# A change to a kernel

A Trainium2 kernel in Tile. Each change is traced through the code before it is run; then its result is given, and at the end why.

## The inputs

From the reference program:

~~~python
D_MODEL = 1024
BATCH = 1
SEQ = 256
DEPTH = 2
N_MIXERS = 2
N_POOL_GROUPS = 4
POOL_GROUP = D_MODEL // N_POOL_GROUPS
POOL_WINDOWS = (2, 4, 8, 16)
N_HEADS = 16
QK_NOPE = 64
QK_ROPE = 32
V_HEAD = 64
Q_LORA = D_MODEL // 4
KV_LORA = D_MODEL // 8
ROPE_THETA = 10000.0
D_FF = 11 * D_MODEL // 4
Q_BLOCK = 128
EPS = 1e-6
N_MOD = 9
N_POOL_LAYERS = (DEPTH + 1) // 2
N_MLA_LAYERS = DEPTH // 2
ATTN_SCALE = (QK_NOPE + QK_ROPE) ** -0.5
DEPTH_2 = 1
N_HEADS_A = 8
N_KV_HEADS_A = 2
HEAD_DIM_A = 64
IDX_HEADS = 8
IDX_DIM = 64
TOPK_MAX = 256
CONV_CH = 512
CONV_WIDTH = 31
N_MEM = 256
MEM_HEADS = 4
MEM_HEAD_DIM = 128
N_BRANCHES = 3
N_GROUPS = 4
EXPERTS_PER_GROUP = 8
N_EXPERTS = N_GROUPS * EXPERTS_PER_GROUP
TOP_K_INNER = 2
D_FF_EXPERT = 256
IN_COLS = sum(SPLIT_SIZES)
_drawn_inputs = setup_inputs
def setup_inputs(seed=0):
    out = dict(first_inputs(seed))
    for name, value in second_inputs(seed + 1).items():
        if name != "x":
            out[name + "_2"] = value
    return out
def setup_inputs(seed=0):
    import zlib
    import numpy as np
    out = dict(_drawn_inputs(seed))
    spreads = {}
    factors = {'pool_b': 2.883,
     'mla_q_norm': 4.269,
     'g_mix_2': 3.305,
     'b_gate_2': 8.0,
     'g_qa_2': 8.0,
     'g_ka_2': 8.0,
     'g_idx_k_2': 5.437,
     'conv_b_2': 8.0,
     'ln_g_2': 15.05,
     'ln_b_2': 37.712,
     'g_mem_2': 8.0,
     'g_qm_2': 8.0,
     'g_km_2': 8.0,
     'b_rg_2': 64.0,
     'b_re_2': 58.167,
     'g_ffn_2': 7.681}
    for name, (base, spread) in spreads.items():
        noise = np.random.default_rng([zlib.crc32(name.encode()), seed]).standard_normal(out[name].shape)
        drawn = base * np.exp(spread * noise) if base else spread * noise
        out[name] = __import__('jax').numpy.asarray(drawn.astype(out[name].dtype))
    for name, factor in factors.items():
        out[name] = (out[name] * factor).astype(out[name].dtype)
    return out
~~~

## The kernel

This version passes the check below. Parts that the changes do not touch are left out, as marked.

~~~python
from contextlib import ExitStack, contextmanager
import numpy as np
import concourse.bacc as bacc
import concourse.bass as bass
import concourse.tile as tile
from concourse import mybir
from concourse.bass_utils import run_bass_kernel_spmd
F32 = mybir.dt.float32
F32R = mybir.dt.float32r
AF = mybir.ActivationFunctionType
OP = mybir.AluOpType
AX = mybir.AxisListType
PSUM = bass.MemoryType.PSUM
S = 256
D = 1024
# ... lines 16 to 18 left out
N_EXP = 32
SLOTS = 64
# ... lines 21 to 26 left out
WARM = 2, 2, 4, 2
MAN = {mybir.EngineType.PE, mybir.EngineType.SP}
UNIT = 1024
# ... lines 30 to 97 left out
def pool_window():
# ... lines 99 to 101 left out
    for g, w in enumerate(WINDOWS):
        lo, hi = np.clip(t - w // 2, 0, S), np.clip(t + w // 2, 0, S)
# ... lines 104 to 187 left out
def col_array(a):
    out = []
    for name, w in COLS:
        out.append(np.reshape(a[name], (w, 128)).T)
# ... lines 192 to 194 left out
CONSTS = [("ident", 128), ("o1024", 128), ("ones", 128), ("mhalf", 32), ("o512", 128),
          ("rope32", 64), ("rope64", 128), ("causal", 512), ("half", 2), ("quarter", 4),
          ("before", 128), ("fold", 128), ("iota", 64), ("iota8", 8), ("slot", 1)]
BIG = 3e38
GONE = -3.3e38
NEG = -1e30
# ... lines 201 to 211 left out
def const_array():
# ... lines 213 to 215 left out
    causal = np.where(q[None, :] <= q[:, None], BIG, -BIG).astype(np.float32)
    rows = lambda v: np.broadcast_to(np.asarray(v, np.float32).reshape(1, -1), (128, np.size(v)))
    c = {
        "ident": np.eye(128, dtype=np.float32),
# ... lines 220 to 227 left out
        "causal": causal.reshape(2, 128, S).transpose(1, 0, 2).reshape(128, 512),
# ... lines 229 to 232 left out
        "quarter": (i[:, None] // 32 == np.arange(4)),
    }
    return np.ascontiguousarray(np.concatenate([c[n] for n, _ in CONSTS], 1).astype(np.float32))
class Feed:
    def __init__(self, b, stream, blocks, raw_bufs, unit_bufs):
# ... lines 238 to 245 stand in the diff
        self.taken = []
        self.slot_of = {}
        self.left = [len(blk) for blk in blocks]
        self.loaded = 0
        for _ in range(min(self.R, len(blocks))):
            self.load()
    def load(self):
        i = self.loaded
        if i < len(self.blocks):
            n = len(self.blocks[i]) * UNIT
# ... lines 256 to 261 left out
    def src(self, k):
        i, q, _ = self.units[k]
        assert i < self.loaded
        return self.raw[i % self.R][:, q * UNIT:(q + 1) * UNIT]
    def can(self):
# ... lines 267 to 270 left out
        return i < self.loaded and (not needs_place(u) or bool(self.open))
# ... lines 272 to 277 left out
    def start_now(self):
        k = self.started
        u = self.units[k][2]
        if needs_place(u):
            s = self.slot_of[k] = self.open.pop(0)
            if u[0] != "mem":
                self.nc.scalar.copy(self.hi[s], self.src(k))
        self.started += 1
    def end_now(self):
# ... lines 287 to 290 left out
        elif u[0] == "mem":
            self.b.mem_unit(k, self.src(k))
        elif needs_place(u):
            s = self.slot_of[k]
            self.nc.vector.tensor_sub(self.lo[s], self.src(k), self.hi[s].bitcast(F32))
# ... lines 296 to 307 left out
    def until(self, u):
        k = self.place[u]
# ... lines 310 to 314 left out
    def place(self):
# ... lines 316 to 318 left out
    def take(self, u, hold=False):
        k = self.until(u)
        s = self.slot_of[k]
        if not hold:
            self.taken.append(s)
        return self.hi[s], self.lo[s]
    def free(self, n=1):
        self.open += self.taken[:n]
        del self.taken[:n]
    def whole(self, u):
        k = self.until(u)
# ... lines 330 to 342 stand in the diff
COMMON = ("sqa", "sq", "sqh", "z", "diag", "ry", "gc", "shc", "scc", "rc", "rce")
class Build:
    def __init__(self, tc, ins, keep, psum):
        self.tc, self.nc, self.ins, self.keep = tc, tc.nc, ins, keep
        banks = [psum.tile([128, 512], F32, name=f"bank{i}") for i in range(8)]
        self.F, self.Y = banks[:4], banks[4:]
        self.co, ncol = col_offsets()
        self.cols = keep.tile([128, ncol], F32, name="cols")
        self.ko, ncon = const_offsets()
        self.last = self.ko["before"]
        self.con = keep.tile([128, self.last], F32, name="con")
# ... lines 354 to 357 left out
        self.rows = keep.tile([128, nrow], F32, name="rows")
        self.x = keep.tile([128, KT, S], F32, name="x")
        self.early = self.ko["mhalf"] + 32
        self.gate = []
        self.rings = {}
    pt_bufs = rope_bufs = 2
    share = False
    def first_loads(self, pool):
        nc, c, n = self.nc, self.ins["c"], self.early
        self.mod = [pool.tile([128, 72], F32, name=f"mod{l}") for l in range(2)]
        self.sc = pool.tile([128, D], F32, name="sc")
        nc.scalar.dma_start(self.sc, bass.AP(tensor=c.tensor, offset=c.offset, ap=[[0, 128], [1, D]]))
# ... lines 370 to 373 left out
        nc.scalar.activation(self.sc, self.sc, AF.Silu)
# ... lines 375 to 381 left out
    def streams(self, pool):
        self.stream = lambda name, dtype: pool.tile([128, KT, 258], dtype, name=name, tag=name)
        self.hh, self.hl = self.stream("hh", F32R), self.stream("hl", F32R)
        self.r = pool.tile([128, S], F32, name="r")
        for h in (self.hh, self.hl):
# ... lines 387 to 393 left out
    def const(self, name):
        o, n = self.ko[name], dict(CONSTS)[name]
        if o >= self.last:
            return self.con2[:, o - self.last:o - self.last + n]
        return self.con[:, o:o + n]
    @contextmanager
    def behind(self):
        with ExitStack() as st:
            for i in self.gate:
# ... lines 403 to 405 left out
    def phase(self, name):
        old = self.tmp
        with self.tc.tile_pool(name=name, bufs=1) as self.tmp:
            yield
        self.tmp = old
    def t(self, name, shape, dtype=F32, bufs=2, tag=None):
        if name in self.rings:
            self.rings[name].append(self.rings[name].pop(0))
            return self.rings[name][-1]
        pool = self.base if name in COMMON else self.tmp
        kw = {} if tag is None else {"tag": tag}
        return pool.tile([128] + list(shape), dtype, name=name, bufs=bufs, **kw)
    def ada_unit(self, u, raw):
        _, l, t = u
        self.nc.vector.scalar_tensor_tensor(raw, raw, 1.0, self.sc, op0=OP.mult, op1=OP.mult,
                                            accum_out=self.mod[l][:, t:t + 1])
# ... lines 422 to 457 left out
    def spread_cols(self, rc, bank, out=None):
        nc = self.nc
        d = self.t("diag", [2, 128], bufs=1)
        nc.vector.tensor_scalar(d[:, 0], self.const("ident"), rc[:, 0:1], None, op0=OP.mult)
# ... lines 462 to 466 left out
    def squares(self, pairs, added=3):
# ... lines 468 to 482 left out
    def mm3(self, out, w, x, start, stop):
        nc = self.nc
        for i, (a, b) in enumerate(((w[0], x[0]), (w[1], x[0]), (w[0], x[1]))):
            nc.tensor.matmul(out, a, b, start=start and i == 0, stop=stop and i == 2,
                             skip_group_check=True)
    def split(self, hi, lo, src):
        self.nc.scalar.copy(hi, src)
        self.nc.vector.tensor_sub(lo, src, hi.bitcast(F32))
    def split_scaled(self, hi, lo, src, scale):
        a = self.nc.scalar.activation(hi, src, AF.Copy, scale=scale)
        return a, self.nc.vector.scalar_tensor_tensor(lo, src, scale, hi.bitcast(F32), op0=OP.mult, op1=OP.subtract)
    def pair(self, name, shape, src, bufs=2):
        hi, lo = self.t(name + "h", shape, F32R, bufs), self.t(name + "l", shape, F32R, bufs)
        self.split(hi, lo, src)
        return hi, lo
# ... lines 498 to 501 left out
    def normal(self, k, sh, sca):
        nc = self.nc
        z = self.t("z", [S], bufs=self.rope_bufs)
        hi, lo = self.h_at(k)
# ... lines 506 to 508 left out
        nc.scalar.activation(hi, z, AF.Identity, bias=sh[:, k:k + 1])
# ... lines 510 to 520 left out
    def post(self, y2, g, sca, fill=(), gated=True):
        nc = self.nc
        self.gate = []
        fill = fill or (lambda: self.warm(WARM[0], self.F[3]), lambda: self.warm(WARM[1], self.F[2]))
# ... lines 525 to 533 left out
        def lo_part(k):
            hi, lo = self.h_at(k)
# ... lines 536 to 558 left out
    def ffn(self, l, s, pre=None):
        nc, f, F, Y = self.nc, self.feed, self.F, self.Y
        w, act = {}, {}
        def bank(j):
# ... lines 563 to 665 left out
    def pool(self):
        nc, f, F, Y = self.nc, self.feed, self.F, self.Y
        tok = [slice(0, 128), slice(128, 256)]
        A, G = (F[0], F[1]), ((F[2], F[3]), (Y[0], Y[1]))
        pw = [f.take(("pw", q)) for q in range(2)]
        at = lambda ps, g: ps[g // 2][:, (g % 2) * S:(g % 2 + 1) * S]
        for kt in range(KT):
# ... lines 673 to 679 left out
        for q in range(2):
            nc.scalar.copy(sw[:, q], A[q])
        rc = self.rstd_cols(self.squares(self.xs), Y[2], "o1024")
        gs = [(self.t(f"ps{t}h", [2, 512], F32R, 1), self.t(f"ps{t}l", [2, 512], F32R, 1)) for t in range(2)]
        for q in range(2):
            for t in range(2):
                v = self.t("pg", [512], bufs=2)
                nc.vector.scalar_tensor_tensor(v, G[t][q], rc[:, t:t + 1], sw[:, q], op0=OP.mult, op1=OP.add)
                self.split(gs[t][0][:, q], gs[t][1][:, q], v)
# ... lines 689 to 694 left out
        for g in range(4):
            ps = (Y[3], F[0], F[1], Y[2])[g]
            for d in range(2):
                for t in range(2):
                    for i in range(2):
                        c = (g % 2) * S + d * 128
                        nc.tensor.matmul(ps[:, d * S:(d + 1) * S], gs[t][i][:, g // 2, c:c + 128],
                                         pm[t][:, g * S:(g + 1) * S], start=d == 0 and t == 0 and i == 0,
                                         stop=t == 1 and i == 1, skip_group_check=True)
# ... lines 704 to 706 left out
            for d in range(2):
                k = 2 * g + d
                nc.scalar.activation(y[:, k], m[:, d], AF.Identity, bias=bs[:, k:k + 1],
                                     scale=self.col("pool_scale", k))
        f.free(2)
        return y
    def transposed(self, out, src):
        self.nc.tensor.transpose(out, src, self.const("ident"))
    def rope(self, out, src, table, t, heads, half):
        nc = self.nc
        tab = self.const(table).rearrange("p (c t h) -> p c t h", c=2, t=2)
# ... lines 718 to 720 left out
        for c, (u, v), op in ((0, (x1, x2), OP.subtract), (1, (x2, x1), OP.add)):
# ... lines 722 to 726 left out
    def softmax(self, src, scale=None, cols=None):
        nc = self.nc
        mx, nb, sm, rs = (self.t("sm" + c, [2], bufs=3) for c in "mbsr")
        nc.vector.tensor_reduce(mx, src, axis=AX.X, op=OP.max)
        p = self.t("smp", [2, S], bufs=self.pt_bufs)
        if cols is None:
            nc.vector.tensor_scalar(nb, mx, -scale, None, op0=OP.mult)
        else:
            nc.vector.scalar_tensor_tensor(nb, mx, -1.0, cols, op0=OP.mult, op1=OP.mult)
        for b in range(2):
            nc.scalar.activation(p[:, b], src[:, b], AF.Exp, bias=nb[:, b:b + 1],
                                 scale=scale if cols is None else cols[:, b:b + 1], accum_out=sm[:, b:b + 1])
        nc.vector.reciprocal(rs, sm)
        nc.vector.tensor_scalar(p[:, 0], p[:, 0], rs[:, 0:1], None, op0=OP.mult)
        if self.share:
            nc.scalar.activation(p[:, 1], p[:, 1], AF.Copy, scale=rs[:, 1:2])
        else:
            nc.vector.tensor_scalar(p[:, 1], p[:, 1], rs[:, 1:2], None, op0=OP.mult)
        return p
    def by_key(self, p, bank):
        pt = bank.rearrange("p (a b) -> p a b", a=2)
# ... lines 748 to 754 stand in the diff
    def mla_shift(self):
        def piece(n):
            for q in (2 * n, 2 * n + 1):
                w = self.feed.take(("li", q), True)
                for k in (2 * q, 2 * q + 1):
                    c = slice((k % 2) * 416, (k % 2 + 1) * 416)
                    self.mm3(self.F[0][:, :416], self.shift_at(k), (w[0][:, c], w[1][:, c]), k == 0, k == KT - 1)
        return lambda: piece(0), lambda: piece(1)
    def mla(self):
        nc, f, F, Y = self.nc, self.feed, self.F, self.Y
        tok = [slice(0, 128), slice(128, 256)]
        parts = self.squares(self.xs, 2)
        for k in range(KT):
            w = f.held(("li", k // 2))
            rhs = tuple(p[:, (k % 2) * 416:(k % 2 + 1) * 416] for p in w)
            for out, x in ((F[1], self.h_at(k, tok[0])), (F[2], self.h_at(k, tok[1]))):
                self.mm3(out[:, :416], x, rhs, k == 0, k == KT - 1)
# ... lines 772 to 775 left out
        two = lambda name, shape: tuple(self.t(name + c, shape, F32R, 1) for c in "hl")
        cqT, kvT, krT = two("cqT", [2, S]), two("kvT", [S]), self.t("krT", [S], F32R, 1)
# ... lines 778 to 780 left out
        nc.scalar.copy(sw, F[0][:, :416])
        for c in (slice(0, 256), slice(256, 416)):
            for t in range(2):
                nc.vector.scalar_tensor_tensor(lat[:, t, c], F[1 + t][:, c], rc[:, t:t + 1], sw[:, c],
                                               op0=OP.mult, op1=OP.add)
# ... lines 786 to 788 left out
        for c in range(2):
            self.split_scaled(cqT[0][:, c], cqT[1][:, c], Y[0][:, c * S:(c + 1) * S], self.col("mla_q_norm", c))
        ss = self.t("lss", [2, 2], bufs=1)
        jk = self.t("ljk", [S], bufs=1)
        for i, (c, n) in enumerate(((slice(256, 384), 128), (slice(0, 256), 256))):
            for t in range(2):
                nc.scalar.activation(jk[:, :n], lat[:, t, c], AF.Square, scale=float(n) ** -0.5,
# ... lines 796 to 799 left out
        for t in range(2):
            for k in range(2):
                c = slice(k * 512, (k + 1) * 512)
                self.mm3(Y[2 + t], (cqT[0][:, k, tok[t]], cqT[1][:, k, tok[t]]), (w[0][:, c], w[1][:, c]),
# ... lines 804 to 810 left out
        for t in range(2):
# ... lines 812 to 815 left out
            self.split(k2[:, t, :, 0], k2[:, t, :, 1], twice)
        for t in range(2):
            self.transposed(Y[1][:, tok[t]], kv[:, t])
        self.split(*kvT, Y[1][:, :S])
# ... lines 820 to 857 left out
    def attend_stages(self, kv, cqT, kvT, krT, qr, rq):
        b, nc, f = self, self.nc, self.feed
        F, Y = self.F, self.Y
# ... lines 861 to 864 left out
        qn, ql, q2, qt, p, pt = {}, {}, {}, {}, {}, {}
        of = lambda w, h: tuple(a[:, (h % 8) * 128:(h % 8 + 1) * 128] for a in w[h // 8])
        class Stages:
# ... lines 868 to 893 left out
            def scores(self, h):
                ps, q = S2[h % 2], ql[h // 2]
                for t in range(2):
                    out = ps[:, t * S:(t + 1) * S]
                    b.mm3(out, (q[0][:, h % 2, tok[t]], q[1][:, h % 2, tok[t]]), kvT, t == 0, False)
                    nc.tensor.matmul(out, qt[h // 2][:, h % 2, tok[t]], krT, start=False, stop=True,
                                     skip_group_check=True)
# ... lines 901 to 933 left out
    def whole_tile(self, ps, unit, x, start=True):
        w, done = self.feed.whole(unit)
        for k in range(KT):
            self.nc.tensor.matmul(ps, w[:, k * 128:(k + 1) * 128], x[:, k], start=start and k == 0, stop=k == KT - 1,
                                  skip_group_check=True)
        done()
    def feature_tile(self, ps, unit, x):
        w = self.feed.take(unit)
        for k in range(KT):
            c = slice(k * 128, (k + 1) * 128)
            self.mm3(ps, (w[0][:, c], w[1][:, c]), x[k], k == 0, k == KT - 1)
        self.feed.free()
    def mem_unit(self, k, src):
        nc, u = self.nc, self.feed.units[k][2]
        s = self.feed.slot_of[k]
        hi, lo = self.feed.hi[s], self.feed.lo[s]
        for i in range(4):
            c = slice(i * S, (i + 1) * S)
            self.split_scaled(hi[:, c], lo[:, c], src[:, c], self.col("g_mem_2", 4 * u[1] + i))
        src = src.rearrange("p (k t) -> p k t", k=4)
        for i in (0, 2):
            first = u[1] == 0 and i == 0
            sq = self.memsq if first else self.msq
            nc.scalar.activation(sq, src[:, i:i + 2], AF.Square)
            if not first:
                nc.vector.tensor_add(self.memsq, self.memsq, sq)
    def mem_products(self, name, banks):
        f = self.feed
        m = [f.take(("mem", q), True) for q in range(2)]
        at = lambda k, t: tuple(p[:, (k % 4) * S + t * 128:(k % 4) * S + (t + 1) * 128] for p in m[k // 4])
        def part(q):
            w = f.take((name, q))
            for i in range(2):
                k = 2 * q + i
                c = slice(i * 512, (i + 1) * 512)
                for t in range(2):
                    self.mm3(banks[t], at(k, t), (w[0][:, c], w[1][:, c]), k == 0, k == KT - 1)
# ... lines 971 to 973 left out
    def tokens(self, banks, name, units, n, per, between=None):
        f = self.feed
        for q in range(units):
            w = f.take((name, q))
            for i in range(min(per, KT - per * q)):
                k = per * q + i
                c = slice(i * n, (i + 1) * n)
                for t in range(2):
                    self.mm3(banks[t][:, :n], self.h_at(k, slice(t * 128, (t + 1) * 128)), (w[0][:, c], w[1][:, c]),
# ... lines 983 to 987 left out
    def head_scale(self, src, heads, dim, name):
        nc = self.nc
        ss = self.t(name + "s", [2, heads], bufs=1)
        for t in range(2):
            sq = self.t("smp", [2, S], bufs=self.pt_bufs).rearrange("p a b -> p (a b)")[:, :heads * dim]
            nc.scalar.activation(sq, src[:, t], AF.Square, scale=float(dim) ** -0.5)
            nc.vector.tensor_reduce(ss[:, t], sq.rearrange("p (h d) -> p h d", h=heads), axis=AX.X, op=OP.add)
        r = self.rsqrt(ss.rearrange("p a b -> p (a b)"), 2 * heads, name)
        return r.rearrange("p (a b) -> p a b", a=2)
    def turn_tiles(self, dst, src, banks):
        for q in range(2):
# ... lines 999 to 1002 left out
            self.split(dst[0][:, 2 * q:2 * q + 2].rearrange("p a b -> p (a b)"),
                       dst[1][:, 2 * q:2 * q + 2].rearrange("p a b -> p (a b)"), banks[q])
    def mixer(self, rc, rcm):
        nc, f, F, Y = self.nc, self.feed, self.F, self.Y
        tok = [slice(0, 128), slice(128, 256)]
        two = lambda name, shape, tag=None: tuple(
            self.base.tile([128] + shape, F32R, name=name + c, bufs=1, tag=(tag or name) + c) for c in "hl")
        wide = lambda name, tag: self.base.tile([128, KT * S], F32, name=name, bufs=1, tag=tag)
# ... lines 1011 to 1033 stand in the diff
                self.whole_tile(ps, ("gt", k), xn)
            else:
                self.feature_tile(ps, ("gt", k), xp)
            nc.scalar.activation(self.gates[:, k % 8], ps, AF.Tanh, scale=0.5, bias=hb[:, k:k + 1])
        def gated(dst, q):
            g = self.gates[:, 2 * q:2 * q + 2]
            nc.vector.scalar_tensor_tensor(dst.rearrange("p a b -> p (a b)"), g.rearrange("p a b -> p (a b)"), 1.0,
                                           self.Y[q], op0=OP.add, op1=OP.mult)
        with self.phase("early"):
            kr, qm = halves(wide("tok0", "M"))
            qis, qir = halves(wide("tok1", "G"))
# ... lines 1045 to 1051 stand in the diff
            self.tokens((F[0], F[1]), "qi", 4, 512, 2, lambda q: q == 0 and self.spread_cols(rc, Y[3], self.r))
            rk = self.head_scale(kr, 4, 128, "mkr")
            for t in range(2):
                for h in range(4):
                    c = slice(h * 128, (h + 1) * 128)
                    nc.vector.scalar_tensor_tensor(kr[:, t, c], kr[:, t, c], rk[:, t, h:h + 1], self.row("g_km_2"),
                                                   op0=OP.mult, op1=OP.mult)
            for t in range(2):
                nc.scalar.activation(qis[:, t], F[t], AF.Copy, scale=rc[:, t:t + 1])
            self.indexer_keys(kvs)
# ... lines 1062 to 1065 left out
            for t in range(2):
                nc.scalar.activation(qm[:, t], F[2 + t], AF.Copy, scale=rc[:, t:t + 1])
# ... lines 1068 to 1074 left out
            kq = self.attention_keys(kvs, vp)
            self.tokens((Y[2], Y[3]), "qa", 4, 512, 2)
            xn, q2 = (self.stream(n, F32) for n in ("hh", "hl"))
# ... lines 1078 to 1082 left out
            for t in range(2):
                nc.scalar.activation(qas[:, t], Y[2 + t], AF.Copy, scale=rc[:, t:t + 1])
            p, pt = {}, {}
            def scores(h):
                ps = F[2 + h % 2]
                for b in range(2):
                    self.mm3(ps[:, b * S:(b + 1) * S], (qmT[0][:, h, tok[b]], qmT[1][:, h, tok[b]]),
                             (km[0][:, h], km[1][:, h]), b == 0, b == 1)
                p[h] = self.softmax(ps.rearrange("p (a b) -> p a b", a=2), cols=rm[:, :, h])
            def values(h):
                c = slice(h * 128, (h + 1) * 128)
# ... lines 1094 to 1102 stand in the diff
            for h in range(7):
                if h < 4:
                    self.linear_unit(h, F[h % 2], u, xn)
                if h == 0:
                    self.turn_tiles(km, kr, (Y[0], Y[1]))
                    self.turn_tiles(qmT, qm, (Y[2], Y[3]))
# ... lines 1109 to 1118 left out
                if 2 <= h < 6:
                    pt[h - 2] = self.by_key(p.pop(h - 2), Y[0])
                if h == 6:
                    indexed(4, 6)
                if h >= 3:
                    values(h - 3)
                f.pump(2)
            indexed(6, 8)
# ... lines 1127 to 1156 stand in the diff
                self.rows_product(("br", 2, k), (om[0][:, k], om[1][:, k]), k == 0, k == 3)
            hi, lo = self.stream("hl", F32R), two("xl", [4, S], "D")
            xp = [(hi[:, k, :S], lo[k // 4][:, k % 4]) for k in range(KT)]
            for k in range(KT):
                self.split(*xp[k], xn[:, k])
            m = eight(wide("m", "M"))
            self.gates = eight(wide("gates", "G"))
            for h in range(8):
                gate(16 + h, F[h % 2])
# ... lines 1166 to 1170 left out
            for i in range(2, 11):
                if i < 8:
                    scores(i)
                if i < 10:
                    pt[i - 2] = self.by_key(p.pop(i - 2), F[1])
                    gate(i - 2, Y[i % 2])
# ... lines 1177 to 1179 left out
            f.release(("mem", 1))
            self.Y, self.F = [Y[2], Y[3], F[2], F[3]], [Y[0], Y[1], F[0], F[1]]
            F = self.F
            for k in range(4):
                self.rows_product(("br", 0, k), (oa[0][:, k], oa[1][:, k]), k == 0, k == 3)
            for q in range(4):
                d = self.t("gd", [2, S], bufs=1)
                gated(d, q)
                nc.vector.tensor_add(m[:, 2 * q:2 * q + 2], m[:, 2 * q:2 * q + 2], d)
            self.gates = eight(wide("gates", "G"))
# ... lines 1190 to 1196 stand in the diff
                    c = slice(d * 128, (d + 1) * 128)
                    self.mm3(self.yt(d), (w[k][0][:, c], w[k][1][:, c]), ob[k], d % 2 == 0 and k == 0, k == 3)
            f.free(4)
            hi, lo = self.stream("hl", F32R), two("ml", [4, S], "D")
            for q in range(4):
# ... lines 1202 to 1205 left out
                self.split_scaled(hi[:, t, :S], lo[q // 2][:, 2 * (q % 2):2 * (q % 2) + 2], m[:, t], 0.5)
            self.Y, self.F = F, self.Y
            for k in range(KT):
                self.rows_product(("wo", k), (hi[:, k, :S], lo[k // 4][:, k % 4]), k == 0, k == KT - 1)
            for q in range(4):
                nc.vector.tensor_add(self.xs(q), self.xs(q), self.y2(q))
            self.hh, self.hl = self.stream("hh", F32R), self.stream("hl", F32R)
            f.until(("eu", 0, 2))
    def indexer_keys(self, kvs):
        nc = self.nc
        rk = self.head_scale(kvs[:, :, 256:320], 1, 64, "ki")
        self.kd, ki = self.t("kd", [2, 128], bufs=1), self.t("kin", [2, 128], bufs=1)
        self.wi = self.t("wi", [2, 8], bufs=1)
        for t in range(2):
            nc.vector.scalar_tensor_tensor(ki[:, t, :64], kvs[:, t, 256:320], rk[:, t], self.row("g_idx_k_2"),
# ... lines 1221 to 1223 left out
        nc.vector.tensor_scalar(self.wi, kvs[:, :, 320:328], float(np.float32(8) ** np.float32(-0.5)), None, op0=OP.mult)
    def attention_keys(self, kvs, vp):
        nc = self.nc
        rk = self.head_scale(kvs[:, :, :128], 2, 64, "ka")
        ka, kr = self.t("kin", [2, 128], bufs=1), self.t("kq", [2, 128], bufs=1)
        heads = lambda a, h: a.rearrange("p (h d) -> p h d", h=h)
        for t in range(2):
            for h in range(2):
# ... lines 1232 to 1238 stand in the diff
        nc = self.nc
        heads = lambda a, h: a.rearrange("p (h d) -> p h d", h=h)
        rq = self.head_scale(qas, 8, 64, "qa")
        g = self.row("g_qa_2")[:, None, :].to_broadcast([128, 8, 64])
        for t in range(2):
# ... lines 1244 to 1247 left out
    def linear_unit(self, i, bank, u, x):
        nc = self.nc
        for half, unit in ((0, i), (1, 4 + i)):
            self.whole_tile(bank[:, half * S:(half + 1) * S], ("cv", unit), x, half == 0)
            self.feed.pump()
        g = self.t("glg", [S], bufs=1, tag="ra")
        nc.scalar.activation(g, bank[:, S:], AF.Tanh, scale=0.5)
        nc.vector.scalar_tensor_tensor(u[:, i, 30:], g, 1.0, bank[:, :S], op0=OP.add, op1=OP.mult)
    def conv(self, u, yc):
        nc = self.nc
        for i in range(4):
            for j in range(31):
                w = self.col("conv_w_2", i * 31 + j)
                if j == 0:
                    nc.vector.tensor_scalar(yc[:, i], u[:, i, :S], w, None, op0=OP.mult)
                else:
                    nc.vector.scalar_tensor_tensor(yc[:, i], u[:, i, j:j + S], w, yc[:, i], op0=OP.mult, op1=OP.add)
            nc.scalar.activation(yc[:, i], yc[:, i], AF.Identity, scale=0.5, bias=self.col("conv_b_2", i))
    def index_score(self, h, ps, qiT, kiT, wi, sc, tok):
        nc = self.nc
        for b in range(2):
            self.mm3(ps[:, b * S:(b + 1) * S], (qiT[0][:, h // 2, tok[b]], qiT[1][:, h // 2, tok[b]]),
                     (kiT[0][:, h % 2], kiT[1][:, h % 2]), b == 0, b == 1)
        nc.scalar.activation(ps, ps, AF.Relu, scale=0.125)
        re = ps.rearrange("p (a b) -> p a b", a=2)
        for b in range(2):
            if h == 0:
                nc.vector.tensor_scalar(sc[:, b], re[:, b], wi[:, b, h:h + 1], 0.0, op0=OP.mult, op1=OP.add)
# ... lines 1276 to 1282 stand in the diff
        for b in range(2):
            for _ in range(8):
# ... lines 1285 to 1295 stand in the diff
            nc.tensor.matmul(bank[:, :S], self.const("o512"), y[:, i], start=i == 0, stop=i == 3)
# ... lines 1297 to 1305 stand in the diff
        fill(FILL[0], FILL[1])
        rc = self.rstd_cols(sq, bank2, "o512")
        fill(FILL[1], FILL[2])
        self.table(AF.Silu)
        self.spread_cols(rc, bank, rl)
        for i in range(4):
            z = self.t("lnz", [S])
            nc.vector.scalar_tensor_tensor(z, y[:, i], self.col("ln_g_2", i), rl, op0=OP.mult, op1=OP.mult)
            nc.scalar.activation(z, z, AF.Silu, bias=self.col("ln_b_2", i))
            self.split(*ob[i], z)
        fill(FILL[2], 8)
    def small(self, name, shape):
        return self.base.tile([128] + shape, F32, name=name, bufs=1)
    def first_of(self, v, shape, name):
        nc = self.nc
        m, c, lo = self.small(name + "m", shape[:-1]), self.small(name + "c", shape), self.small(name + "l", shape[:-1])
        full = [128] + shape
        wide = lambda a: a[..., None].to_broadcast(full)
        iota = self.const("iota8")[:, :shape[-1]]
        iota = iota[(slice(None),) + (None,) * (len(shape) - 1)].to_broadcast(full)
        return c, m, [lambda: nc.vector.tensor_reduce(m, v, axis=AX.X, op=OP.max),
                      lambda: nc.vector.tensor_tensor(c, v, wide(m), op=OP.is_equal),
                      lambda: nc.vector.scalar_tensor_tensor(c, c, -100.0, iota, op0=OP.mult, op1=OP.add),
                      lambda: nc.vector.tensor_reduce(lo, c, axis=AX.X, op=OP.min),
                      lambda: nc.vector.tensor_tensor(c, c, wide(lo), op=OP.is_equal)]
    def route(self, logits, rc, h2_part):
        nc, O, B = self.nc, self.Y, self.F
        gl, el = self.small("lgg", [2, 4]), self.small("lge", [8, 8])
        o = self.ro["b_rg_2"][0]
        for c, out in ((slice(4, 36), el.rearrange("p (t g) e -> p t (g e)", t=2)), (slice(0, 4), gl)):
            for t in range(2):
                nc.vector.scalar_tensor_tensor(out[:, t], logits[:, t, c], rc[:, t:t + 1],
                                               self.rows[:, o + c.start:o + c.stop], op0=OP.mult, op1=OP.add)
# ... lines 1339 to 1344 left out
        nc.vector.scalar_tensor_tensor(e2, o1, -BIG, el, op0=OP.mult, op1=OP.add)
# ... lines 1346 to 1353 left out
        ps = O[2][:, :2 * N_EXP]
        nc.tensor.matmul(ps[:, :N_EXP], self.const("before"), mask[:, 0], start=True, stop=True, skip_group_check=True)
        nc.tensor.matmul(ps[:, N_EXP:], self.const("ones"), mask[:, 0], start=False, stop=False, skip_group_check=True)
        nc.tensor.matmul(ps[:, N_EXP:], self.const("before"), mask[:, 1], start=False, stop=True, skip_group_check=True)
        h2_part(0)
        nc.vector.scalar_tensor_tensor(self.rank, ps.rearrange("p (t e) -> p t e", t=2), 1.0, mask, op0=OP.add, op1=OP.mult)
        return gl, og, gm, o1, m1, o2, m2
    def weights(self, gl, og, gm, o1, m1, o2, m2):
# ... lines 1362 to 1364 left out
        for t in range(2):
            nc.scalar.activation(ge[:, t], gl[:, t], AF.Exp, bias=ng[:, t:t + 1], accum_out=gs[:, t:t + 1])
# ... lines 1367 to 1369 left out
        two = lambda a: a.rearrange("p (t g) -> p t g", t=2)
        nc.vector.scalar_tensor_tensor(two(w1), two(w2), 1.0, gs[:, :, None].to_broadcast([128, 2, 4]),
                                       op0=OP.add, op1=OP.mult)
# ... lines 1373 to 1386 left out
        ps = O[2][:, :2 * N_EXP]
        nc.tensor.matmul(ps, self.const("ones"), n.rearrange("p t e -> p (t e)"), start=True, stop=True)
        nl = self.small("nl", [1])
        nc.vector.tensor_reduce(nl, ps, axis=AX.X, op=OP.add)
        nc.vector.tensor_copy(self.n_late, nl)
    def moe(self):
        nc, f, O, B = self.nc, self.feed, self.Y, self.F
# ... lines 1394 to 1468 left out
    def experts(self, h2, oh, rows, then):
        nc, f, O, B = self.nc, self.feed, self.Y, self.F
        xt, yb = {}, {}
        Y = B[2:]
# ... lines 1473 to 1501 left out
        own = [slice(0, SLOTS), slice(SLOTS, 2 * SLOTS)]
# ... lines 1503 to 1515 left out
        def place(p, G):
            sel = self.t("sel", [2, 2, SLOTS], F32R, 2)
            ident = self.const("ident")[:, :2 * N_EXP].rearrange("p (a e) -> p a e", a=2)[:, :, 2 * p:2 * p + 2]
            nc.scalar.copy(sel, ident[:, :, :, None].to_broadcast([128, 2, 2, SLOTS]))
            sel = sel.rearrange("p a e s -> p a (e s)")
            for i, (c, part) in enumerate(((1, 0), (0, 0), (0, 1))):
                nc.tensor.matmul(G[:, S * (i > 0):S * (i > 0) + S], sel[:, c], rows[part], start=i == 0, stop=i != 1,
                                 skip_group_check=True)
            s, c = self.t("sct", [S], F32R, 2), self.t("scw", [1], bufs=2)
            nc.vector.tensor_scalar(s, G[:, :S], self.const("slot"), None, op0=OP.is_equal)
# ... lines 1526 to 1555 left out
        self.gate = []
# ... lines 1557 to 1584 left out
    def overflow(self, h2, late, blocks):
        nc, O, B = self.nc, self.Y, self.F
# ... lines 1587 to 1600 left out
        for e in range(N_EXP):
# ... lines 1602 to 1606 left out
            nc.tensor.matmul(cw, self.const("ident")[:, e:e + 1].to_broadcast([128, 128]), lT, start=True, stop=True)
# ... lines 1608 to 1618 left out
            for i in range(2):
                for d in range(KT):
                    out = O[d // 2][:, (d % 2) * S:(d % 2 + 1) * S]
                    nc.tensor.matmul(out, w[:, 4 + i, d * 128:(d + 1) * 128], a[:, i],
                                     start=e == 0 and i == 0 and d % 2 == 0, stop=e == N_EXP - 1 and i == 1,
                                     skip_group_check=True)
        self.finish()
    def finish(self):
        nc, O, B = self.nc, self.Y, self.F
# ... lines 1628 to 1631 left out
def body(tc, ins, out, stop=None):
    nc = tc.nc
    with tc.tile_pool(name="keep", bufs=1) as keep, tc.tile_pool(name="ps", bufs=1, space=PSUM) as psum, \
            tc.manual_schedule(engines=MAN), tc.tile_pool(name="t0", bufs=1) as t0:
# ... lines 1636 to 1642 left out
        rcx, rcm = t0.tile([128, 2], F32, name="rcx"), t0.tile([128, 2], F32, name="rcm")
        b.memsq = t0.tile([128, 2, S], F32, name="memsq")
        b.msq = t0.tile([128, 2, S], F32, name="msq")
        with tc.tile_pool(name="t1", bufs=1) as b.base:
# ... lines 1647 to 1688 left out
            F, Y = b.F, b.Y
# ... lines 1690 to 1700 left out
        with tc.tile_pool(name="t2", bufs=1) as b.base:
# ... lines 1702 to 1708 left out
        with tc.tile_pool(name="t3", bufs=1) as b.base:
# ... lines 1710 to 1725 left out
    tiles = lambda x: np.ascontiguousarray(x.T.reshape(KT, 128, S).transpose(1, 0, 2))
# ... lines 1727 to 1748 left out
~~~

## The check

Each version is built for the chip and then run in the instruction-level simulator with its race detector on. The run must end, and the outputs must be finite and agree with the reference within bounds. A version can fail by a data race, a semaphore race, a deadlock, NaN or inf, wrong values, a read of memory that it has not written, or a refusal by the build. The simulator fills memory that was never written with NaN and refuses most reads of bytes that still belong to an earlier tile. Tile gives a tile its slot at its first write; tiles of one tag take their slots in the order in which the code first writes them, while other ready work may be reordered; a deadlock over slots is found when the kernel is built.

## Change 1, to the kernel above

~~~diff
--- before.py
+++ after.py
@@ -238,8 +238,7 @@
         self.b, self.nc, self.stream, self.blocks = b, b.nc, stream, blocks
         self.R, self.U = raw_bufs, unit_bufs
         self.raw = [b.keep.tile([128, BLK], F32, name=f"raw{i}") for i in range(self.R)]
-        self.hi = [b.keep.tile([128, UNIT], F32R, name=f"whi{i}", tag=f"whi{i}") for i in range(self.U)]
-        self.lo = [b.keep.tile([128, UNIT], F32R, name=f"wlo{i}") for i in range(self.U)]
+        self.hi, self.lo = (list(a) for a in zip(*(self.places(s) for s in range(self.U))))
         self.units = [(i, q, u) for i, blk in enumerate(blocks) for q, u in enumerate(blk)]
         self.started = self.ended = 0
         self.open = list(range(self.U))
@@ -330,13 +329,16 @@
         return self.src(k), lambda: self.finish(k)
     def as_float(self, u):
         s = self.slot_of[self.place[u]]
-        a, self.hi[s] = self.b.keep.tile([128, UNIT], F32, name="wf", tag=f"whi{s}"), None
+        a = [self.b.keep.tile([128, UNIT], F32, name=f"wf{c}", tag=f"w{c}{s}") for c in ("hi", "lo")]
+        self.hi[s] = self.lo[s] = None
         return a
     def release(self, u):
         s = self.slot_of[self.place[u]]
         if self.hi[s] is None:
-            self.hi[s] = self.b.keep.tile([128, UNIT], F32R, name=f"whi{s}", tag=f"whi{s}")
-        self.open.append(self.slot_of[self.place[u]])
+            self.hi[s], self.lo[s] = self.places(s)
+        self.open.append(s)
+    def places(self, s):
+        return [self.b.keep.tile([128, UNIT], F32R, name=f"w{c}{s}", tag=f"w{c}{s}") for c in ("hi", "lo")]
     def held(self, u):
         s = self.slot_of[self.place[u]]
         return self.hi[s], self.lo[s]
@@ -748,7 +750,9 @@
         for kt in range(2):
             for b in range(2):
                 self.transposed(pt[:, kt, b * 128:(b + 1) * 128], p[:, b, kt * 128:(kt + 1) * 128])
-        return self.pair("pt", [2, S], pt, self.pt_bufs)
+        out = self.t("pt", [2, S], bufs=self.pt_bufs)
+        self.nc.scalar.copy(out, pt)
+        return out
     def masked(self, dst, src, name, n):
         for i in range(n):
             self.split_scaled(dst[0][:, i], dst[1][:, i], src, self.const(name)[:, i:i + 1])
@@ -1011,23 +1015,21 @@
         halves = lambda a: [a[:, 1024 * i:1024 * (i + 1)].rearrange("p (t c) -> p t c", t=2) for i in range(2)]
         eight = lambda a: a.rearrange("p (k t) -> p k t", k=KT)
         h8 = lambda a: a.rearrange("p (h d) -> p h d", h=8)
-        vm, km, qmT, om = two("vm", [2, 512], "A"), two("km", [4, S], "B"), two("qmT", [4, S], "C"), two("om", [4, S], "D")
+        vm, km, qmT, om = self.base.tile([128, 2, 512], F32, name="vm", bufs=1), two("km", [4, S], "B"), two("qmT", [4, S], "C"), two("om", [4, S], "D")
         kiT = two("kiT", [2, S], "K")
-        vp = [two("vp%d" % i, [2, 128]) for i in range(2)]
+        vp = [self.base.tile([128, 2, 128], F32, name="vp%d" % i, bufs=1) for i in range(2)]
         u = self.t("u", [4, S + 30], bufs=1)
         yc = self.t("yc", [4, S], bufs=1)
         hb = self.t("hb", [24], bufs=1)
         nc.vector.memset(u[:, :, :30], 0.0)
         nc.vector.tensor_scalar(hb, self.col("b_gate_2", 0, 24), 0.5, None, op0=OP.mult)
         for i in range(2):
-            for c in range(2):
-                nc.vector.memset(vp[i][c].bitcast(F32), 0.0)
+            nc.vector.memset(vp[i], 0.0)
         qiT = tuple(a.rearrange("p (k t) -> p k t", k=4) for a in f.held(("mem", 0)))
         more = [[a[:, i * 512:(i + 1) * 512].rearrange("p (a b) -> p a b", a=2) for i in range(2)]
-                for a in (f.as_float(("mem", 1)), f.held(("mem", 1))[1])]
-        self.rings = {"smp": [self.base.tile([128, 2, S], F32, name="smp")] + more[0]}
-        for c, a in zip("hl", more[1]):
-            self.rings["pt" + c] = [self.base.tile([128, 2, S], F32R, name="pt" + c, tag="pt" + c), a]
+                for a in f.as_float(("mem", 1))]
+        own = [self.base.tile([128, 2, S], F32, name=n) for n in ("smp", "pt")]
+        self.rings = {"smp": [own[0]] + more[0], "pt": [own[1]] + more[1]}
         def gate(k, bank):
             ps = bank[:, (k % 2) * S:(k % 2 + 1) * S]
             if k >= 16:
@@ -1045,7 +1047,7 @@
             for t in range(2):
                 nc.scalar.activation(kr[:, t], F[t], AF.Copy, scale=rcm[:, t:t + 1])
             for t in range(2):
-                self.split_scaled(vm[0][:, t], vm[1][:, t], F[2 + t], rcm[:, t:t + 1])
+                nc.scalar.activation(vm[:, t], F[2 + t], AF.Copy, scale=rcm[:, t:t + 1])
             kvs = self.t("kvs", [2, 328], bufs=1)
             for t in range(2):
                 nc.vector.tensor_scalar(kvs[:, t], Y[t][:, :328], rc[:, t:t + 1], None, op0=OP.mult)
@@ -1094,9 +1096,9 @@
                 out = Y[1][:, (h % 2) * S:(h % 2 + 1) * S]
                 a = pt.pop(h)
                 for kt in range(2):
-                    self.mm3(out, (vm[0][:, kt, c], vm[1][:, kt, c]), (a[0][:, kt], a[1][:, kt]), kt == 0, kt == 1)
+                    nc.tensor.matmul(out, vm[:, kt, c], a[:, kt], start=kt == 0, stop=kt == 1, skip_group_check=True)
                 self.split(om[0][:, h], om[1][:, h], out)
-            sc, bias = self.msq, self.memsq
+            sc = self.msq
             def indexed(lo, hi):
                 for h in range(lo, hi):
                     self.index_score(h, (F[2], Y[3])[h % 2], qiT, kiT, self.wi, sc, tok)
@@ -1127,30 +1129,32 @@
             f.release(("mem", 0))
             qaT = two("qaT", [4, S], "B")
             self.turn_tiles(qaT, qar, (F[0], F[1]))
-            self.index_select(sc, bias)
             kaT = two("kaT", [2, S], "K")
             for t in range(2):
                 self.transposed(F[2][:, tok[t]], kq[:, t])
             self.masked(kaT, F[2][:, :S], "half", 2)
         with self.phase("late"):
             oa = two("oa", [4, S], "C")
+            bias, ident = self.t("bias", [2, S], F32R, 1), self.t("identr", [128], F32R, 1)
+            nc.scalar.copy(ident, self.const("ident"))
+            self.index_select(sc, self.memsq, bias)
             p, pt = {}, {}
             def scores(i):
                 j, g = i // 2, i % 2
                 ps = F[2 + i % 2]
                 for b in range(2):
                     self.mm3(ps[:, b * S:(b + 1) * S], (qaT[0][:, j, tok[b]], qaT[1][:, j, tok[b]]),
-                             (kaT[0][:, g], kaT[1][:, g]), b == 0, b == 1)
-                s = self.t("ats", [2, S], bufs=1)
-                nc.vector.tensor_add(s, ps.rearrange("p (a b) -> p a b", a=2), bias)
-                p[i] = self.softmax(s, 0.125)
+                             (kaT[0][:, g], kaT[1][:, g]), b == 0, False)
+                nc.tensor.matmul(ps, ident, bias.rearrange("p a b -> p (a b)"), start=False, stop=True,
+                                 skip_group_check=True)
+                p[i] = self.softmax(ps.rearrange("p (a b) -> p a b", a=2), 0.125)
             def values(i):
                 j, g = i // 2, i % 2
                 out = F[0][:, :S]
                 a = pt.pop(i)
                 for kt in range(2):
-                    self.mm3(out, (vp[g][0][:, kt], vp[g][1][:, kt]), (a[0][:, kt], a[1][:, kt]),
-                             g == 0 and kt == 0, g == 1 and kt == 1)
+                    nc.tensor.matmul(out, vp[g][:, kt], a[:, kt], start=g == 0 and kt == 0, stop=g == 1 and kt == 1,
+                                     skip_group_check=True)
                 if g:
                     self.split(oa[0][:, j], oa[1][:, j], out)
             for k in range(4):
@@ -1190,7 +1194,7 @@
             self.conv(u, yc)
             ob = self.stream("hh", F32R)
             ob = [(ob[:, i, :S], ob[:, 4 + i, :S]) for i in range(4)]
-            self.conv_norm(yc, ob, F[2], F[3], lambda lo, hi: [gate(8 + k, F[k % 2]) for k in range(lo, hi)])
+            self.conv_norm(yc, own, ob, F[2], F[3], lambda lo, hi: [gate(8 + k, F[k % 2]) for k in range(lo, hi)])
             w = [f.take(("br", 1, k)) for k in range(4)]
             for d in range(KT):
                 for k in range(4):
@@ -1232,7 +1236,7 @@
                 c = slice(h * 64, (h + 1) * 64)
                 nc.vector.scalar_tensor_tensor(ka[:, t, c], kvs[:, t, c], rk[:, t, h:h + 1], self.row("g_ka_2"),
                                                op0=OP.mult, op1=OP.mult)
-                self.split(vp[h][0][:, t, c], vp[h][1][:, t, c], kvs[:, t, 128 + h * 64:128 + (h + 1) * 64])
+                nc.scalar.copy(vp[h][:, t, c], kvs[:, t, 128 + h * 64:128 + (h + 1) * 64])
             self.rope(heads(kr[:, t], 2), heads(ka[:, t], 2), "rope64", t, 2, 32)
         return kr
     def attention_queries(self, qas, qar):
@@ -1276,7 +1280,7 @@
             else:
                 nc.vector.scalar_tensor_tensor(sc[:, b], re[:, b], wi[:, b, h:h + 1], sc[:, b],
                                                op0=OP.mult, op1=OP.add)
-    def index_select(self, sc, bias):
+    def index_select(self, sc, tmp, bias):
         nc = self.nc
         causal = self.const("causal").rearrange("p (a b) -> p a b", a=2)
         nc.vector.tensor_tensor(sc, sc, causal, op=OP.min)
@@ -1285,11 +1289,11 @@
                 m8 = self.t("m8", [8])
                 nc.vector.max(m8, sc[:, b])
                 nc.vector.match_replace(out=sc[:, b], in_to_replace=m8, in_values=sc[:, b], imm_value=GONE)
-        nc.vector.tensor_scalar(bias, causal, 0.0, None, op0=OP.is_gt)
-        nc.vector.scalar_tensor_tensor(bias.rearrange("p a b -> p (a b)"), sc.rearrange("p a b -> p (a b)"), GONE,
-                                       bias.rearrange("p a b -> p (a b)"), op0=OP.is_equal, op1=OP.mult)
-        nc.vector.tensor_scalar(bias, bias, -NEG, NEG, op0=OP.mult, op1=OP.add)
-    def conv_norm(self, y, ob, bank, bank2, fill):
+        nc.vector.tensor_scalar(tmp, causal, 0.0, None, op0=OP.is_gt)
+        nc.vector.scalar_tensor_tensor(tmp.rearrange("p a b -> p (a b)"), sc.rearrange("p a b -> p (a b)"), GONE,
+                                       tmp.rearrange("p a b -> p (a b)"), op0=OP.is_equal, op1=OP.mult)
+        nc.vector.tensor_scalar(bias, tmp, -NEG, NEG, op0=OP.mult, op1=OP.add)
+    def conv_norm(self, y, squares, ob, bank, bank2, fill):
         nc = self.nc
         fill(0, FILL[0])
         for i in range(4):
@@ -1297,9 +1301,7 @@
         sq = []
         for i in range(4):
             nc.vector.tensor_sub(y[:, i], y[:, i], bank[:, :S])
-            if i % 2 == 0:
-                two = self.base.tile([128, 2, S], F32, name="csq", tag="pt" + "hl"[i // 2])
-            s = two[:, i % 2]
+            s = squares[i // 2][:, i % 2]
             nc.scalar.activation(s, y[:, i], AF.Square)
             sq.append(s)
         rl = self.t("rl", [S], bufs=1)
~~~

### Trace

1. Hunks in order.
   - `Feed.__init__`: `hi` and `lo` now come from `places(s)`, tags `whi{s}`/`wlo{s}`.
   - `as_float`/`release`: both tiles of a place become F32 and later return to F32R.
   - `by_key`: one F32 `pt` copy replaces an F32R pair.
   - `mixer` set-up: `vm` and `vp` become single F32 tiles; rings are `smp` and `pt`, three entries each.
   - `vm` fill and early `values`: one activation, one fp32 matmul.
   - `late`: new `bias` and `identr` in F32R; `index_select` moves here; the bias is added on the PE; `ats` goes.
   - `conv_norm`: squares go to `own` instead of `csq` tiles. `attention_keys`: plain copy into `vp`. `index_select`: scratch `tmp` (memsq), result `bias`.

2. `places` runs inside `__init__` after `self.b` is set, so `self.b.keep` exists. `zip(*...)` over U pairs gives U `hi` and U `lo` tiles, each [128,1024] F32R. Each tag holds one slot, because `keep` has `bufs=1`.

3. Does `as_float(("mem", 1))` take `lo` from somebody who still needs it under the old name? It sets `hi[s]` and `lo[s]` to None. The older code already set `hi[s]` to None at this line, and `mem_products` obtains both parts through `take`. A later call there would have received None for `hi`, so `mem_products` must be called earlier, and its products are likely traced earlier too. The only later lookup of mem 1's `lo` was the `f.held(("mem", 1))[1]` that the diff deletes. `qiT` is held from mem 0, another place. Likely closed.

4. Slot order on `wlo{s}`: the mem tile is written by `split_scaled` and read by the products; then `wflo` is written by `by_key`; then the tile from `release` is written by a later unit. Code order of first writes is the same. `wflo`'s first write waits for the products' reads, which depend on nothing later. `release(("mem", 1))` is traced after the late loop `for i in range(2, 11)`, whose work includes the last `by_key(p.pop(8-1))`. After it, `conv_norm` uses `own`, not the ring halves, so no printed line touches `wf` again. No cycle appears.

5. Rings by hand. `t` rotates and returns the last entry. For `pt`: call 0 gives own[1], call 1 gives wflo columns 0..511, call 2 gives columns 512..1023, call 3 gives own[1]. Early, `by_key(h-2)` precedes `values(h-3)`, so two are live at once; h=3 writes pt[1] and reads pt[0]; h=6 only reads pt[3]. Three entries suffice. For `smp`, at step i scores(i) writes while i-1 and i-2 remain, three live, three entries, as the order of entries was before. `softmax` writes both halves of p, and `by_key` copies all [2,S], so nothing unwritten is read.

6. `by_key` transposes four 128x128 blocks into the bank, then the ScalarE reads PSUM and writes SBUF, both legal. Is its shape used elsewhere as a pair? The two printed consumers both index `a[:, kt]`. The inside of `attend_stages` is left out; its argument `kv` is a single tile that `transposed` takes with the F32 identity, which does not suggest consumption of an F32R pair, and the point cannot be settled further.

7. Early `values`: `vm[:, kt, c]` is [128,128] F32, `a[:, kt]` is [128,256] F32; both operands have one dtype. Start at kt 0, stop at kt 1, output in Y[1], half h%2. Opening the other half clears the bank's bits, but h's group ends before h+1's begins. `vm` is written by activations for t = 0 and 1, so all 1024 columns exist.

8. `vp[i]` is [128,2,128], zeroed whole by `memset`. `attention_keys` then writes columns h*64..h*64+63 for both t. The other 64 columns stay 0, so g=0 and g=1 can accumulate into `F[0][:, :S]`: start at g 0 kt 0, stop at g 1 kt 1. Between the two heads `by_key` uses F[1] and the printed gates use Y, so the group's bits survive.

9. Late `scores`: for b=0, mm3 starts with `start=True`, clearing the 2 KiB bank. For b=1 no start is given, so columns 256..511 overwrite and then add. All stops are False. The identity matmul then writes 512 columns, exactly one bank, with `start=False`; every bit is set, so it adds, as the Trainium skill's "PSUM — Partial Sum Buffer" states for a matmul without `first_mm`. `ident.T @ bias` is `bias`, row for row, and the flattened (a b) matches `b*S + key`.

10. Could the identity product spoil values? Allowed entries: 1*1e30-1e30 = 0, exactly. Masked entries are about -1e30, finite, and 0 times that is a zero. F32R rounding of -1e30 does not matter. `softmax` forms 0.125*ps + nb; masked terms go to exp of about -1e29, which is 0, and each causal row keeps a key. No inf arises.

11. Who writes `bias` and `identr` before the first score? `scalar.copy` writes `identr` whole as F32R; the last `tensor_scalar` of `index_select` writes `bias` whole as F32R. VectorE already writes F32R in `split`. The tiles open in the late pool before the loops. `tmp` is memsq and `sc` is msq, both in `t0`, which outlive the phase; `sc` was completed by `indexed(6, 8)`. The new home of `m8` is the late pool through `self.t`. Closed.

12. `softmax` now reads PSUM directly: `tensor_reduce` takes one PSUM input, and Exp reads PSUM into SBUF. The early branch has the same form of operands. The next write of F[2], at i+2, waits for those readers by Tile's tracking, and the readers do not wait for it.

13. `conv_norm`: squares 0,1 fill own[0], squares 2,3 fill own[1], each [128,256] F32. Earlier `smp`/`pt` readers in those tiles are ordered by their tile histories. The filler is `gate`, which touches neither ring. All four remain intact until `rstd_cols(sq, ...)`.

14. Space: `late` gains 2048+512 and drops 2048 B, so 512 B. In base, `vp` drops from 4 to 2 tiles of 1024 B, a saving of 2048 B; `pt` saves 2048 B. `vm` saves 4096 B, or costs 4096 B if tag A has an unprinted user; even then base is level. Growth is at most 512 B; the full total cannot be formed.

15. Weighing: no printed line yields a fault. The riskiest new access is the bias accumulation into F[2]/F[3], closed by `start=False` after two score halves that set every column's bit. The residue is an unprinted `by_key` user and a few hundred bytes of space. The forecast is that the version runs and agrees with the reference.

Verdict before the run: it passes the check (chance of passing: 83 in 100).

### Result

The version passed the check.

## Why change 1 passed

A near version deadlocked:

~~~text
DeadlockException: Deadlock detected!
Tile wlo4_12125 (needed by I-12391, InstTensorTensor from kernel.py::294) is waiting for a slot of tag 'wlo4' (without tag= or offset=, a tile's tag is its name) of pool 'keep' (bufs=1); all of that tag's slots are held by wflo_10741.
If the tiles on a line above must be live at the same time, raise bufs= for their tag or give some of them another tag.
  line 1745, in kernel: with tile.TileContext(nc) as tc:
~~~

From that version to this one:

~~~diff
--- before.py
+++ after.py
@@ -1029,5 +1029,6 @@
         more = [[a[:, i * 512:(i + 1) * 512].rearrange("p (a b) -> p a b", a=2) for i in range(2)]
                 for a in f.as_float(("mem", 1))]
-        self.rings = {n: [self.base.tile([128, 2, S], F32, name=n)] + a for n, a in zip(("smp", "pt"), more)}
+        own = [self.base.tile([128, 2, S], F32, name=n) for n in ("smp", "pt")]
+        self.rings = {"smp": [own[0]] + more[0], "pt": [own[1]] + more[1]}
         def gate(k, bank):
             ps = bank[:, (k % 2) * S:(k % 2 + 1) * S]
@@ -1194,5 +1195,5 @@
             ob = self.stream("hh", F32R)
             ob = [(ob[:, i, :S], ob[:, 4 + i, :S]) for i in range(4)]
-            self.conv_norm(yc, ob, F[2], F[3], lambda lo, hi: [gate(8 + k, F[k % 2]) for k in range(lo, hi)])
+            self.conv_norm(yc, own, ob, F[2], F[3], lambda lo, hi: [gate(8 + k, F[k % 2]) for k in range(lo, hi)])
             w = [f.take(("br", 1, k)) for k in range(4)]
             for d in range(KT):
@@ -1293,5 +1294,5 @@
                                        tmp.rearrange("p a b -> p (a b)"), op0=OP.is_equal, op1=OP.mult)
         nc.vector.tensor_scalar(bias, tmp, -NEG, NEG, op0=OP.mult, op1=OP.add)
-    def conv_norm(self, y, ob, bank, bank2, fill):
+    def conv_norm(self, y, squares, ob, bank, bank2, fill):
         nc = self.nc
         fill(0, FILL[0])
@@ -1301,5 +1302,5 @@
         for i in range(4):
             nc.vector.tensor_sub(y[:, i], y[:, i], bank[:, :S])
-            s = self.rings["pt"][i // 2][:, i % 2]
+            s = squares[i // 2][:, i % 2]
             nc.scalar.activation(s, y[:, i], AF.Square)
             sq.append(s)
~~~

The fragile place is the life of `wflo`, the second tile of `as_float(("mem", 1))`. `f.release(("mem", 1))` calls `places(s)`, whose new `wlo` tile needs the same single slot, since the pool has `bufs=1`. Every access to the old tile must therefore be able to finish without any work that needs the new one. In this version the last write is `by_key(p.pop(i - 2), F[1])` at i = 9; it and the `values` that reads it come before the release, and `conv_norm` squares into `own`.

The near version squared into `self.rings["pt"][i // 2]`. `by_key` turns that ring 4 times early and 8 times late; 12 turns of three entries restore the order, so entry 0 is the base tile and entry 1 is columns 0 to 511 of `wflo`. Squares 2 and 3 thus touched `wflo` after the release.

The message states the rule and names the holder: `wlo4_12125`, needed by I-12391, waits for a slot held by `wflo_10741`. I-12391 is an InstTensorTensor, which fits the `tensor_sub` of `end_now`. Likely the products of a `gate` in `conv_norm`'s first `fill`, earlier on the scheduled PE, wait for such a unit, while the squares wait for `conv_norm`'s later products; the message does not name that pair. `own` removes the late access.

The trace in hindsight. Step 4 decided it: it followed `wflo` to the release and noted "`conv_norm` uses `own`, not the ring halves". Step 14 is false in "512 B" and "Growth is at most 512 B": step 11 had moved `m8` into the late pool, two buffers of 32 B, so late gains 2048 + 512 + 64 - 2048 = 576 B. Step 6 rested on the left-out part of `attend_stages` and on a guess from `kv`; step 10's "F32R rounding of -1e30 does not matter" was also unsupported by a skill page. The pass settles for the simulator the doubts about the unprinted `by_key` user and the space. A chip run is not run.

To carry over. When scratch buffers are views of a borrowed tile whose slot is given back, count the ring's turns and check that no use after the release in code order still lands in the borrowed tile.
